# A change to a kernel

A Trainium2 kernel in Tile. Each change is traced through the code before it is run; then its result is given, and at the end why.

## The inputs

From the reference program:

~~~python
D_MODEL = 1024
BATCH = 1
SEQ = 1024
DEPTH = 1
RET_HEADS = 4
RET_DK = 128
RET_DV = 128
RET_CHUNK = 128
RET_FWD_DECAY_OFFSET = 5.0
RET_BWD_DECAY_OFFSET = 5.5
RET_THETA_BASE = 10000.0
DIFF_HEADS = 4
DIFF_DH = 64
DIFF_DV = 2 * DIFF_DH
Q_BLOCK = 128
N_BUCKETS = 32
MAX_DISTANCE = 128
N_EXPERTS = 16
EXPERT_FF = 1024
CAPACITY_FACTOR = 2
NORM_EPS = 1e-6
RET_QK_W = RET_HEADS * RET_DK
RET_V_W = RET_HEADS * RET_DV
DIFF_QK_W = DIFF_HEADS * DIFF_DH
DIFF_V_W = DIFF_HEADS * DIFF_DV
N_BRANCHES = 2
IN_SIZES = (RET_QK_W, RET_QK_W, RET_V_W, RET_V_W,
            DIFF_QK_W, DIFF_QK_W, DIFF_QK_W, DIFF_QK_W, DIFF_V_W,
            D_MODEL, D_MODEL)
IN_COLS = sum(IN_SIZES)
kernel_name = 'hybrid_retention_diffattn_ec_moe'
_drawn_inputs = setup_inputs
def setup_inputs(seed: int = 0) -> dict:
    key = jax.random.key(seed)
    ks = jax.random.split(key, 24)
    f32 = jnp.float32
    nrm = lambda k, shape, s: jax.random.normal(k, shape, f32) * s
    gain = lambda k, shape: 1.0 + 0.02 * jax.random.normal(k, shape, f32)
    L, D = DEPTH, D_MODEL
    return {
        'x': nrm(ks[0], (BATCH, SEQ, D), 1.0),
        'c': nrm(ks[1], (BATCH, D), 1.0),
        'w_ada': nrm(ks[2], (L, D, 6 * D), D ** -0.5),
        'b_ada': nrm(ks[3], (L, 6 * D), 0.01),
        'norm_mix_g': gain(ks[4], (L, D)),
        'w_in': nrm(ks[5], (L, D, IN_COLS), D ** -0.5),
        'ret_gn_g': gain(ks[6], (L, RET_V_W)),
        'diff_subln_g': gain(ks[7], (L, DIFF_DV)),
        'lambda_q1': nrm(ks[8], (L, DIFF_DH), 0.1),
        'lambda_k1': nrm(ks[9], (L, DIFF_DH), 0.1),
        'lambda_q2': nrm(ks[10], (L, DIFF_DH), 0.1),
        'lambda_k2': nrm(ks[11], (L, DIFF_DH), 0.1),
        'w_ret_out': nrm(ks[12], (L, RET_V_W, D), RET_V_W ** -0.5),
        'w_diff_out': nrm(ks[13], (L, DIFF_V_W, D), DIFF_V_W ** -0.5),
        'w_o': nrm(ks[14], (L, D, D), D ** -0.5),
        'rel_bias': nrm(ks[15], (N_BUCKETS, DIFF_HEADS), 0.5),
        'norm_ffn_g': gain(ks[16], (L, D)),
        'w_router': nrm(ks[17], (L, D, N_EXPERTS), D ** -0.5),
        'w_exp_gate': nrm(ks[18], (L, N_EXPERTS, D, EXPERT_FF), D ** -0.5),
        'w_exp_up': nrm(ks[19], (L, N_EXPERTS, D, EXPERT_FF), D ** -0.5),
        'w_exp_down': nrm(ks[20], (L, N_EXPERTS, EXPERT_FF, D), EXPERT_FF ** -0.5),
        'final_g': gain(ks[21], (D,)),
    }
def setup_inputs(seed=0):
    import zlib
    import numpy as np
    out = dict(_drawn_inputs(seed))
    spreads = {}
    factors = {'b_ada': 3.06,
     'norm_mix_g': 3.633,
     'ret_gn_g': 4.72,
     'diff_subln_g': 6.559,
     'lambda_q1': 3.116,
     'lambda_k1': 8.0,
     'lambda_q2': 8.0,
     'norm_ffn_g': 3.662,
     'final_g': 2.749}
    for name, (base, spread) in spreads.items():
        noise = np.random.default_rng([zlib.crc32(name.encode()), seed]).standard_normal(out[name].shape)
        drawn = base * np.exp(spread * noise) if base else spread * noise
        out[name] = __import__('jax').numpy.asarray(drawn.astype(out[name].dtype))
    for name, factor in factors.items():
        out[name] = (out[name] * factor).astype(out[name].dtype)
    return out
~~~

## The kernel

This version passes the check below. Parts that the changes do not touch are left out, as marked.

~~~python
import math
from contextlib import ExitStack
import numpy as np
import concourse.bass as bass
import concourse.tile as tile
from concourse import mybir
from concourse._compat import with_exitstack
F32 = mybir.dt.float32
F32R = mybir.dt.float32r
BF = mybir.dt.bfloat16
I32 = mybir.dt.int32
AF = mybir.ActivationFunctionType
OP = mybir.AluOpType
AX = mybir.AxisListType
PSUM = bass.MemoryType.PSUM
# ... lines 16 to 18 left out
NT = 8
# ... lines 20 to 33 left out
def shape_constants():
# ... lines 35 to 55 left out
    oh = np.zeros((32, 2048), _f)
    oh[bucket, np.arange(2047)] = 1.0
# ... lines 58 to 60 left out
    return {"k_tab": t, "k_dec": dec.reshape(128, 512), "k_cs": cs, "k_oh": oh, "k_cand": cand.reshape(128, 1120), "k_id": np.eye(128, dtype=_f)}
def lay_out(w):
    w_in = np.asarray(w["w_in"])[0]
    rq, rk, rv, rg, q1, q2, k1, k2, dv, gr, gd = np.split(
# ... lines 65 to 75 left out
    win = np.concatenate([blocks(pair(q1, q2)), blocks(pair(k1, k2)), wide(dv),
# ... lines 77 to 80 left out
    def col(v, n=8):
        return np.asarray(v).reshape(n, 128).T
    cols = np.concatenate([col(w["c"]), col(w["norm_mix_g"]), col(np.asarray(w["b_ada"])[0, 0:1024]),
# ... lines 84 to 87 left out
    return {
        "x": np.asarray(w["x"])[0], "w_ada": np.asarray(w["w_ada"])[0], "w_in": win, "w_out": wout,
        "w_o": np.asarray(w["w_o"])[0], "cols": cols, "lam": lam, "rows": rows,
        "gn": np.asarray(w["ret_gn_g"]), "rel_bias": np.asarray(w["rel_bias"]),
# ... lines 92 to 96 left out
def encoder_block(ctx: ExitStack, tc: tile.TileContext, a, out, lim=99, tap=None):
    nc = tc.nc
    V, A, G, T, SY = nc.vector, nc.scalar, nc.gpsimd, nc.tensor, nc.sync
    ctx.enter_context(tc.manual_schedule())
    def r32(ap):
        return ap.bitcast(F32)
    def mm(o, l, r, start, stop):
        T.matmul(o, l, r, start=start, stop=stop)
    def mm3(o, lh, ll, rh, rl, start, stop):
        mm(o, lh, rh, start, False)
        mm(o, lh, rl, False, False)
        mm(o, ll, rh, False, stop)
    def split(hi, lo, src):
        A.activation(hi, src, AF.Copy)
        V.tensor_tensor(lo, src, r32(hi), op=OP.subtract)
    def bcast_rows(ap, n=128):
        return bass.AP(tensor=ap.tensor, offset=ap.offset, ap=[[0, n]] + [list(d) for d in ap.ap[1:]])
    def rsqrt(pool, v, n, tg):
# ... lines 115 to 118 left out
        V.tensor_scalar(i[:], i[:], -1.0, float(0x5F3759DF), op0=OP.mult, op1=OP.add)
# ... lines 120 to 122 left out
        for s in range(3):
# ... lines 124 to 128 left out
            V.scalar_tensor_tensor(y[:], t[:], 1.5, r, op0=OP.add, op1=OP.mult)
            r = y[:]
        return y
    def rms(pool, q, tg):
        v = pool.tile([128, 1], F32, name=tg + "_v", bufs=2)
        V.tensor_scalar(v[:], q, 1.0 / D, EPS, op0=OP.mult, op1=OP.add)
        y = pool.tile([128, 1], F32, name=tg + "_y", bufs=2)
        A.activation(y[:], v[:], AF.Sqrt)
        m = pool.tile([128, 1], F32, name=tg + "_m", bufs=2)
        V.tensor_scalar(m[:], v[:], -0.5, None, op0=OP.mult)
        V.reciprocal(y[:], y[:])
        V.scalar_tensor_tensor(m[:], y[:], m[:], y[:], op0=OP.mult, op1=OP.mult)
        V.scalar_tensor_tensor(y[:], m[:], 1.5, y[:], op0=OP.add, op1=OP.mult)
        return y
    clock = [0]
    later = []
    def defer(n, f):
        later.append((clock[0] + n, f))
# ... lines 147 to 155 left out
    cp = ctx.enter_context(tc.tile_pool(name="cp", bufs=1))
    dp = ctx.enter_context(tc.tile_pool(name="dp", bufs=1, space=DRAM))
# ... lines 158 to 172 left out
    class Weights:
# ... lines 174 to 176 left out
        def ring(self, pool, tag, n):
            self.rings.append((pool, tag, n, []))
        def load(self):
            while self.loads < len(src):
                for pool, tag, n, q in self.rings:
                    if len(q) < n:
                        break
                    if q[0] < self.splits:
                        q.pop(0)
# ... lines 186 to 188 left out
                q.append(self.loads)
# ... lines 190 to 193 left out
        def split_to(self, n):
            while self.splits < min(n, self.loads):
                i = self.splits
                h = ws.tile([128, 1024], F32R, name="hi", bufs=HL)
                l = ws.tile([128, 1024], F32R, name="lo", bufs=HL)
                split(h[:], l[:], self.raw.pop(i)[:])
# ... lines 200 to 204 left out
        def take(self, n=1):
            self.held = self.taken
            self.split_to(self.held + HL)
            r = [self.hl.pop(self.taken + i) for i in range(n)]
            self.taken += n
            return r
    W = Weights()
    W.ring(ws, "raw", 2)
    cols = cp.tile([128, 33], F32, name="cols")
    SY.dma_start(cols[:], a["cols"])
    idt = cp.tile([128, 128], F32, name="idt")
    SY.dma_start(idt[:], a["k_id"])
    ident = idt[:]
    tab = cp.tile([128, C_N], F32, name="tab")
    aff = cp.tile([128, 8, 16], F32, name="aff")
    ones = cp.tile([128, 128], F32, name="ones")
    V.memset(ones[:], 1.0)
# ... lines 222 to 225 left out
    us = dp.tile([4, 2048], F32, name="us")
# ... lines 227 to 237 left out
    hctx = ctx.enter_context(ExitStack())
    hp = hctx.enter_context(tc.tile_pool(name="hp", bufs=1))
    hH = hp.tile([128, 8, 1024], F32R, name="hH")
    hL = hp.tile([128, 8, 1024], F32R, name="hL")
    pctx = ctx.enter_context(ExitStack())
    pp = pctx.enter_context(tc.tile_pool(name="pp", bufs=2, space=PSUM))
    RIGHT = "right"
    sctx = ctx.enter_context(ExitStack())
    sp = sctx.enter_context(tc.tile_pool(name="sp", bufs=1, side=RIGHT))
    sc = cp.tile([128, 8], F32, name="sc")
    A.activation(sc[:], cols[:, 0:8], AF.Silu)
    b1p = cp.tile([128, 8], F32, name="b1p")
    V.tensor_scalar(b1p[:], cols[:, 24:32], 1.0, None, op0=OP.add)
    wa = {}
    def load_wa(j):
        w = sp.tile([128, 8, 2, 128], F32, name="wada", bufs=3)
        for m in range(2):
            SY.dma_start(w[:, :, m, :], a["w_ada"][:, m * 1024 + j * 128:m * 1024 + (j + 1) * 128]
                         .rearrange("(k p) c -> p k c", p=128))
        wa[j] = w
    xT = sp.tile([128, 8, 1024], F32, name="xT")
# ... lines 259 to 270 stand in the diff
        for u in range(2):
            p = pp.tile([128, 4, 128], F32, name="t")
            for k in range(4):
                T.transpose(p[:, k, :], x[:, (u * 4 + k) * 128:(u * 4 + k + 1) * 128], ident)
            o = xT[:, u * 4:u * 4 + 4, t * 128:(t + 1) * 128]
            if u:
# ... lines 277 to 346 stand in the diff
    done = []
    def finish():
        while done:
            done.pop(0)()
    def proj_T(evac):
        (hi, lo), = W.take()
        for half in range(2):
            s = slice(half * 512, half * 512 + 512)
            p = pp.tile([128, 512], F32, name="mm")
            for g in range(4):
                if g == 0:
                    finish()
                for k in range(g * 2, g * 2 + 2):
                    c = slice(k * 128, k * 128 + 128)
                    mm3(p[:], hi[:, c], lo[:, c], hH[:, k, s], hL[:, k, s], k == 0, k == 7)
                if g == 3:
                    done.append(lambda p=p, half=half: evac(p, half))
                yield
    def proj_N(evac):
        hl2 = W.take(2)
        for t2 in range(4):
            p = pp.tile([128, 2, 256], F32, name="mm")
            for u in range(2):
                s = slice((t2 * 2 + u) * 128, (t2 * 2 + u) * 128 + 128)
                for g in range(2):
                    if u == 0 and g == 0:
                        finish()
                    for k in range(g * 4, g * 4 + 4):
                        hi, lo = hl2[g]
                        c = slice((k % 4) * 256, (k % 4) * 256 + 256)
                        mm3(p[:, u, :], hH[:, k, s], hL[:, k, s], hi[:, c], lo[:, c], k == 0, k == 7)
                    if u and g:
                        done.append(lambda p=p, t2=t2: evac(p, t2))
                    yield
    def evac_qk(i):
        f = 0.125 if i < 4 else 1.0
        dst = qs if i < 4 else ks
        def go(p, half):
            oh_ = evp.tile([128, 512], F32R, name="ev0")
            ol_ = evp.tile([128, 512], F32R, name="ev1")
            A.activation(oh_[:], p[:], AF.Copy, scale=f)
            V.scalar_tensor_tensor(ol_[:], p[:], f, r32(oh_[:]), op0=OP.mult, op1=OP.subtract)
            s = slice(half * 512, half * 512 + 512)
            def st():
                SY.dma_start(r32(dst[i % 4, 0, :, s]), r32(oh_[:]))
                SY.dma_start(r32(dst[i % 4, 1, :, s]), r32(ol_[:]))
            defer(2, st)
        return go
    def evac_v(c):
        def go(p, t2):
            oh_ = evp.tile([128, 2, 256], F32R, name="ev0")
            ol_ = evp.tile([128, 2, 256], F32R, name="ev1")
            split(oh_[:], ol_[:], p[:])
            def st():
                for l, o in ((0, oh_), (1, ol_)):
                    SY.dma_start(r32(vs[l, t2 * 256:(t2 + 1) * 256, c * 256:(c + 1) * 256])
                                 .rearrange("(t p) c -> p t c", p=128), r32(o[:]))
            defer(2, st)
        return go
    tiles = {}
    def evac_r(n, c):
        def go(p, t2):
            o = evp.tile([128, 2, 256], F32, name="ev0")
            if n in "vg":
                A.activation(o[:], p[:], AF.Copy)
            else:
                f = KSCALE if n == "k" else 1.0
                t1 = evp.tile([128, 2, 2, 2, 64], F32, name="ev1")
                for u in range(2):
                    t = t2 * 2 + u
                    px = p[:, u, :].rearrange("p (h d) -> p h d", h=4)
                    cb = tiles["cst"][:, t, None, 0:64].to_broadcast([128, 4, 64])
                    sb = tiles["cst"][:, t, None, 64:128].to_broadcast([128, 4, 64])
                    V.scalar_tensor_tensor(o[:, u, :].rearrange("p (h d) -> p h d", h=4), px, f, cb,
                                           op0=OP.mult, op1=OP.mult)
                    V.scalar_tensor_tensor(t1[:, u].rearrange("p h f d -> p (h f) d"), px, f, sb,
# ... lines 423 to 430 stand in the diff
    def gen_d():
        for i in range(3):
            for half in range(2):
                evac_qk(i)(pa[i][half], half)
                tick()
        for i in range(3, 8):
            yield from proj_T(evac_qk(i))
        for c in range(2):
            yield from proj_N(evac_v(c))
        for c in range(2):
            yield from proj_N(evac_r("v", c))
# ... lines 442 to 463 stand in the diff
        ls = sp.tile([128, 2], F32, name="ls")
        lj = sp.tile([128, 64], F32, name="lj")
        nlam = cp.tile([128, 1], F32, name="nlam")
        tiles["nlam"] = nlam
        def load_w(m, k2):
            w = sp.tile([128, 2, 1024], F32, name="wada", bufs=3)
            SY.dma_start(w[:], a["w_ada"][k2 * 256:(k2 + 1) * 256, (m + 2) * 1024:(m + 3) * 1024]
                         .rearrange("(k p) c -> p k c", p=128))
            return w
        order = [(m, k2) for m in range(4) for k2 in range(4)]
        wq = [load_w(*o) for o in order[:2]]
        yield
        for u in range(2):
            V.scalar_tensor_tensor(lj[:], lt[:, 2 * u], 1.0, lt[:, 2 * u + 1], op0=OP.mult, op1=OP.mult,
                                   accum_out=ls[:, u:u + 1])
        A.activation(ls[:], ls[:], AF.Exp)
        V.tensor_tensor(nlam[:], ls[:, 1:2], ls[:, 0:1], op=OP.subtract)
        V.tensor_scalar(nlam[:], nlam[:], -LAM_INIT, None, op0=OP.add)
        for m in range(4):
            ac = sp.tile([128, 1024], F32, name="ac2", bufs=2)
            br = sp.tile([1, 1024], F32, name="br")
            SY.dma_start(br[:], a["rows"][m:m + 1, :])
            for k2 in range(4):
                w = wq.pop(0)
                n = m * 4 + k2 + 2
                if n < 16:
                    wq.append(load_w(*order[n]))
                for u in range(2):
                    k = k2 * 2 + u
                    if k == 0:
                        V.tensor_scalar(ac[:], w[:, 0], sc[:, 0:1], None, op0=OP.mult)
                    else:
                        V.scalar_tensor_tensor(ac[:], w[:, u], sc[:, k:k + 1], ac[:], op0=OP.mult, op1=OP.add)
                yield
            yield
            for u in range(2):
                p = pp.tile([128, 512], F32, name="t")
                mm(p[0:1, :], ones[:, 0:1], ac[:, u * 512:(u + 1) * 512], True, True)
                V.tensor_tensor(br[:, u * 512:(u + 1) * 512], p[0:1, :], br[:, u * 512:(u + 1) * 512], op=OP.add)
            yield
            SY.dma_start(modrow[m:m + 1, :], br[:])
    def weave(main, side, nm, ns):
        i = j = 0
        for _ in main:
            i += 1
            tick()
            while j < ns and j * nm < i * ns:
                j += 1
                tick()
                if next(side, side) is side:
                    j = ns
        for _ in side:
# ... lines 516 to 522 stand in the diff
    nlam = tiles["nlam"]
    if lim < 2:
        return
    actx = ctx.enter_context(ExitStack())
    ap_ = actx.enter_context(tc.tile_pool(name="ap", bufs=1, side=RIGHT))
    cst = tiles["cst"] = ap_.tile([128, 8, 128], F32, name="cst")
    def gen_attn():
        hd, qd = {}, {}
        def load_h(h):
            strip = ap_.tile([128, 1920], F32, name="strip", bufs=1)
            SY.dma_start(strip[:], bass.AP(tensor=bs.tensor, offset=bs.offset + h * 128 * 2047 + 127,
                                           ap=[[2046, 128], [1, 1920]]))
            kk = []
            for s in range(2):
                kt = ap_.tile([128, 1024], F32R, name="kt", bufs=3)
                SY.dma_start(r32(kt[:]), r32(bass.AP(tensor=ks.tensor,
                             offset=ks.offset + h * 262144 + s * 65536, ap=[[131072, 2], [1024, 64], [1, 1024]])))
                kk.append(kt)
            hd[h] = (strip, kk)
        def load_v(h):
            vh = ap_.tile([128, 8, 128], F32R, name="vh")
            vl = ap_.tile([128, 8, 128], F32R, name="vl")
            for l, v in ((0, vh), (1, vl)):
                SY.dma_start(r32(v[:]), r32(vs[l, :, h * 128:(h + 1) * 128]).rearrange("(t p) c -> p t c", p=128))
            hd[h] += (vh, vl)
        def load_q(h, q2):
            qq = []
            for l in range(2):
                q = ap_.tile([128, 2, 256], F32R, name="qt%d" % l, bufs=2)
                for s in range(2):
                    SY.dma_start(r32(q[:, s]), r32(bass.AP(
                        tensor=qs.tensor, offset=qs.offset + h * 262144 + l * 131072 + s * 65536 + q2 * 256,
                        ap=[[0, 2], [1024, 64], [1, 256]])))
                qq.append(q)
            qd[h, q2] = qq
        load_h(0)
        load_q(0, 0)
        load_v(0)
        SY.dma_start(cst[:], a["k_cs"])
        def scores(i):
            h, q2, b = i
            qb = q2 * 2 + b
            strip, kk = hd[h][:2]
            qq = qd[h, q2]
            ps = []
            for s in range(2):
                p = pp.tile([128, 1024], F32, name="big")
                for f in range(2):
                    for l in range(2):
                        mm(p[:, f * 512:(f + 1) * 512], qq[l][:, s, b * 128:(b + 1) * 128],
# ... lines 573 to 617 stand in the diff
            p = pp.tile([128, 512], F32, name="t")
            for k in range(8):
                ah, al = at[h, q2][k // 4]
                mm3(p[:, 0:256], vh[:, k], vl[:, k], ah[:, k % 4], al[:, k % 4], k == 0, k == 7)
            y = ap_.tile([128, 256], F32, name="y")
            A.activation(y[:], p[:, 0:256], AF.Copy)
            defer(2, lambda: SY.dma_start(yds[h, :, q2 * 256:(q2 + 1) * 256], y[:]))
        its = [(h, q2, b) for h in range(4) for q2 in range(4) for b in range(2)]
# ... lines 626 to 631 stand in the diff
                if b == 1 and n + 1 < 32:
# ... lines 633 to 653 stand in the diff
                yield from proj_N(evac_r(n, c))
    weave(gen_r(), gen_attn(), 96, 99)
    finish()
    flush()
    actx.close()
    if lim < 3:
        return
    rctx = ctx.enter_context(ExitStack())
    rp = rctx.enter_context(tc.tile_pool(name="rp", bufs=1, side=RIGHT))
    def gen_ret():
        gsub = rp.tile([128, 1], F32, name="gsub")
        V.tensor_scalar(gsub[:], cols[:, 32:33], 1.0 - LAM_INIT, None, op0=OP.mult)
        dec = rp.tile([128, 512], F32, name="dec")
        gnb = rp.tile([128, 512], F32, name="gnb")
        st = [rp.tile([128, 4, 2, 128], F32, name="st%d" % n) for n in range(8)]
        sf = rp.tile([128, 4, 128], F32, name="sf")
        ys = [(h, slice(f * 512, f * 512 + 512)) for h in range(4) for f in range(2)]
        def load_y(u):
            h, c = ys[u]
            y = rp.tile([128, 512], F32, name="lq", bufs=2)
            SY.dma_start(y[:], yds[h, :, c])
# ... lines 675 to 678 left out
        for u in range(8):
# ... lines 680 to 682 left out
            A.activation(y[:], y[:], AF.Square)
            yield
            p = pp.tile([128, 512], F32, name="t")
            mm(p[0:1, :], ones[:, 0:1], y[:], True, True)
            sr = rp.tile([1, 512], F32, name="lg", bufs=2)
            A.activation(sr[:], p[0:1, :], AF.Copy)
            defer(2, lambda u=u, sr=sr: SY.dma_start(ssd[0:1, u * 512:(u + 1) * 512], sr[:]))
            yield
        def norm_scale():
# ... lines 692 to 695 left out
            V.tensor_scalar(sm_[:], sm_[:], 1.0 / 128, EPS, op0=OP.mult, op1=OP.add)
# ... lines 697 to 734 left out
        for n in range(7, -1, -1):
# ... lines 736 to 739 left out
            for f, cc in ((0, C_KDF), (1, C_KDB)):
                G.tensor_tensor(vd[:, :, f, :], v3, tab[:, cc:cc + 4, None].to_broadcast([128, 4, 128]), op=OP.mult)
            kh = rp.tile([128, 512], F32R, name="kh")
            kl = rp.tile([128, 512], F32R, name="kl")
            split(kh[:], kl[:], o["k"][:])
# ... lines 745 to 750 left out
            split(vh[:], vl[:], vd[:].rearrange("p h f e -> p h (f e)"))
            next(side, None)
            yield
            p = pp.tile([128, 4, 2, 128], F32, name="big")
            for h in range(4):
                c = slice(h * 128, h * 128 + 128)
                mm3(p[:, h].rearrange("p f e -> p (f e)"), kh[:, c], kl[:, c], vh[:, h], vl[:, h], True, True)
            next(side, None)
            yield
            A.activation(st[n][:, :, 0, :], p[:, :, 0, :], AF.Copy)
            if n:
                for h in range(4):
                    V.scalar_tensor_tensor(st[n - 1][:, h, 1, :], st[n][:, h, 1, :], GB128[h], p[:, h, 1, :],
                                           op0=OP.mult, op1=OP.add)
        for _ in side:
            yield
        def last(n, y):
            p = pp.tile([128, 4, 128], F32, name="t")
            for h in range(4):
                T.transpose(p[:, h, :], y[:, h, :], ident)
            yo = rp.tile([128, 4, 128], F32, name="yo")
            A.activation(yo[:], p[:], AF.Copy)
            defer(2, lambda: SY.dma_start(yrs[:, :, n * 128:(n + 1) * 128].rearrange("h e c -> e h c"), yo[:]))
        prev = None
        for n in range(8):
# ... lines 776 to 778 left out
            for x in "kq":
                p = pp.tile([128, 4, 128], F32, name="t")
                for h in range(4):
                    T.transpose(p[:, h, :], o[x][:, h * 128:(h + 1) * 128], ident)
                th[x] = rp.tile([128, 4, 128], F32R, name="th" + x)
                tl[x] = rp.tile([128, 4, 128], F32R, name="tl" + x)
                split(th[x][:], tl[x][:], p[:])
# ... lines 786 to 788 left out
            for f, sr in ((0, sf[:]), (1, st[n][:, :, 1, :])):
                split(sth[:, :, f * 128:f * 128 + 128], stl[:, :, f * 128:f * 128 + 128], sr)
            yield
            p = pp.tile([128, 4, 128], F32, name="t")
            for h in range(4):
                mm3(p[:, h, :], th["k"][:, h], tl["k"][:, h], th["q"][:, h], tl["q"][:, h], True, True)
            sm = rp.tile([128, 512], F32, name="vd")
            V.tensor_tensor(sm[:], p[:].rearrange("p h c -> p (h c)"), dec[:], op=OP.mult)
            if n < 7:
                for h in range(4):
                    V.scalar_tensor_tensor(sf[:, h, :], sf[:, h, :], GF128[h], st[n][:, h, 0, :],
                                           op0=OP.mult, op1=OP.add)
# ... lines 801 to 803 left out
            split(sh[:], sl[:], sm[:])
            vh = rp.tile([128, 512], F32R, name="kh")
            vl = rp.tile([128, 512], F32R, name="kl")
            split(vh[:], vl[:], o["v"][:])
# ... lines 808 to 810 left out
            pc = pp.tile([128, 4, 2, 128], F32, name="big")
            for h in range(4):
                mm3(pc[:, h].rearrange("p f e -> p (f e)"), th["q"][:, h], tl["q"][:, h], sth[:, h], stl[:, h],
                    True, True)
            sg = rp.tile([128, 512], F32, name="sg")
            A.activation(sg[:], o["g"][:], AF.Sigmoid)
            G.tensor_tensor(sg[:], sg[:], o["g"][:], op=OP.mult)
            G.tensor_tensor(sg[:], sg[:], gnb[:], op=OP.mult)
            yield
            pi = pp.tile([128, 4, 128], F32, name="t")
            for h in range(4):
                c = slice(h * 128, h * 128 + 128)
                mm3(pi[:, h, :], sh[:, c], sl[:, c], vh[:, c], vl[:, c], True, True)
            y = rp.tile([128, 4, 128], F32, name="y", bufs=2)
            A.activation(y[:], pi[:], AF.Copy)
            yield
            for f, cc in ((0, C_QDF), (1, C_QDB)):
                for h in range(4):
                    V.scalar_tensor_tensor(y[:, h, :], pc[:, h, f, :], tab[:, cc + h:cc + h + 1], y[:, h, :],
                                           op0=OP.mult, op1=OP.add)
# ... lines 831 to 839 left out
            V.tensor_scalar(ve[:], mv[:, :, 1], EPS, None, op0=OP.add)
            r = rsqrt(rp, ve[:], 4, "gr")
            yield
            for h in range(4):
                V.tensor_scalar(y[:, h, :], y[:, h, :], mv[:, h, 0:1], r[:, h:h + 1], op0=OP.subtract, op1=OP.mult)
            G.tensor_tensor(y[:], y[:], sg[:].rearrange("p (h e) -> p h e", h=4), op=OP.mult)
# ... lines 846 to 850 left out
    def evac_g(i):
        def go(p, half):
            o = evp.tile([128, 512], F32, name="ev0")
            A.activation(o[:], p[:], AF.Sigmoid)
            defer(2, lambda: SY.dma_start(gts[i, :, half * 512:half * 512 + 512], o[:]))
# ... lines 856 to 859 left out
    def load_br(half):
        s = slice(half * 512, half * 512 + 512)
        for nm, sr in (("r", yrs), ("d", ydn)):
# ... lines 863 to 865 left out
            for u in range(2):
                raw = op1.tile([128, 2, 512], F32, name="yraw", bufs=2)
                SY.dma_start(raw[:], sr[u * 2:u * 2 + 2, :, s].rearrange("h e c -> e h c"))
                raws.append(raw)
            yield
            yield
            for u in range(2):
                split(hh[:, u * 2:u * 2 + 2], ll[:, u * 2:u * 2 + 2], raws[u][:])
# ... lines 874 to 892 left out
    weave(gen_g(), gen_side(), 126, 145)
# ... lines 894 to 906 left out
    W.ahead()
    e1 = ctx.enter_context(tc.tile_pool(name="e1", bufs=1))
    pp = ctx.enter_context(tc.tile_pool(name="pq", bufs=1, space=PSUM))
# ... lines 910 to 914 left out
    def rows_in():
# ... lines 916 to 918 left out
        gf = op2.tile([128, 1024], F32, name="xr", bufs=2)
# ... lines 920 to 922 left out
    def out_tile(t, ps, quick):
        E2 = V if quick else G
        rows = slice(t * 128, (t + 1) * 128)
        xr = op2.tile([128, 1024], F32, name="xr", bufs=2)
        SY.dma_start(xr[:], a["x"][rows, :])
        x1 = op2.tile([128, 1024], F32, name="x1", bufs=2)
        V.tensor_tensor(x1[:], ps[:], ga1[:], op=OP.mult)
        yield 1
        E2.tensor_tensor(x1[:], x1[:], xr[:], op=OP.add)
        yield 0 if quick else 2
        sq = op2.tile([128, 1], F32, name="sq", bufs=2)
        A.activation(xr[:], x1[:], AF.Square, accum_out=sq[:])
        SY.dma_start(acc[rows, :], x1[:])
        yield 1
        V.tensor_scalar(sq[:], sq[:], 1.0 / D, EPS, op0=OP.mult, op1=OP.add)
# ... lines 938 to 941 left out
        E2.tensor_tensor(h2[:], h2[:], B2[:], op=OP.add)
# ... lines 943 to 945 left out
        for w in range(2):
            p = pp.tile([128, 4, 128], F32, name="t", bufs=2)
            for k in range(4):
                T.transpose(p[:, k, :], h2[:, (w * 4 + k) * 128:(w * 4 + k + 1) * 128], ident)
            A.activation(h2T[:, w * 4:w * 4 + 4, :], p[:], AF.Copy)
        yield 1
        p = pp.tile([128, 512], F32, name="t", bufs=2)
        for k in range(8):
            mm(p[:, 0:16], h2T[:, k, :], wrt[:, k, :], k == 0, k == 7)
# ... lines 955 to 960 left out
        A.activation(ex[:], p[:, 0:16], AF.Exp, bias=mx[:], accum_out=z[:])
# ... lines 962 to 964 left out
    def step_tails():
        for e in list(tails):
# ... lines 967 to 969 left out
            while True:
                n = next(e[0], None)
                if n is None:
# ... lines 973 to 979 left out
    for half in range(2):
        mh = op1.tile([128, 8, 512], F32R, name="mh")
        ml = op1.tile([128, 8, 512], F32R, name="ml")
        def merge(j, p):
            g = gq.pop((half, j))
            V.tensor_tensor(g[:], p[:], g[:], op=OP.mult)
            G.tensor_tensor(g[:, 0], g[:, 0], g[:, 1], op=OP.add)
            return g
        def merge2(j, g):
            split(mh[:, j], ml[:, j], g[:, 0])
        m1, m2 = [], []
        for j in range(8):
            (hi, lo), = W.take()
            p = pp.tile([128, 2, 512], F32, name="big", bufs=3)
            if j < 7:
                load_gates(half, j + 1)
            for u, nm in enumerate("rd"):
                for k in range(4):
                    c = slice((u * 4 + k) * 128, (u * 4 + k + 1) * 128)
                    mm3(p[:, u], hi[:, c], lo[:, c], br[nm][0][:, k], br[nm][1][:, k], k == 0, k == 3)
                if u == 0 and m1:
                    jj, pp_ = m1.pop()
                    m2.append((jj, merge(jj, pp_)))
                elif u and m2:
                    merge2(*m2.pop())
                step_tails()
                if j == 0 and u == 0:
                    W.load()
            m1.append((j, p))
            if half == 0 and j == 2:
                gf = rows_in()
            if half == 0 and j == 4:
                V.scalar_tensor_tensor(A2[:], A2[:], 1.0, gf[:], op0=OP.add, op1=OP.mult)
                W.ring(e1, "eraw", 10)
                W.load()
        jj, pp_ = m1.pop()
# ... lines 1016 to 1019 left out
        for tg in range(2):
            ps = [pp.tile([128, 1024], F32, name="big", bufs=3) for u in range(2)]
            for k in range(8):
                (hi, lo), = W.take()
                for u in range(2):
                    c = slice((tg * 2 + u) * 128, (tg * 2 + u) * 128 + 128)
                    for f in range(2):
                        w = slice(f * 512, f * 512 + 512)
                        mm3(ps[u][:, w], mh[:, k, c], ml[:, k, c], hi[:, w], lo[:, w], k == 0, k == 7)
# ... lines 1029 to 1031 left out
            for u in range(2):
                t = half * 4 + tg * 2 + u
                tails.append([out_tile(t, ps[u], t >= 6), u])
# ... lines 1035 to 1045 left out
    ep = ctx.enter_context(tc.tile_pool(name="ep", bufs=1, side=RIGHT))
    W.ring(ep, "eraw2", 11)
    W.load()
    W.ahead()
# ... lines 1050 to 1057 left out
    V.tensor_copy(onb[:], ones[:])
    for it in range(10):
# ... lines 1060 to 1064 left out
        p = pp.tile([128, 512], F32, name="t", bufs=2)
        for g in range(8):
            mm(p[:, 0:112], onb[:], cm[:, g].rearrange("p j e -> p (j e)"), g == 0, g == 7)
# ... lines 1068 to 1071 left out
        V.tensor_reduce(ji[:], cn[:].rearrange("p j e -> p e j"), axis=AX.X, op=OP.add)
# ... lines 1073 to 1083 left out
    V.tensor_tensor(m2[0][:, :, 6:13, :], ge[:, :, 1:8, :], ge[:, :, 0:7, :], op=OP.add)
    V.tensor_tensor(m2[1][:, :, 5:13, :], m2[0][:, :, 5:13, :], m2[0][:, :, 3:11, :], op=OP.add)
    V.tensor_tensor(m2[0][:, :, 5:13, :], m2[1][:, :, 5:13, :], m2[1][:, :, 1:9, :], op=OP.add)
    p = pp.tile([128, 512], F32, name="t", bufs=2)
    mm(p[:, 0:256], tri[:], ge[:].rearrange("p f g e -> p (f g e)"), True, False)
    mm(p[:, 0:256], onb[:], m2[0][:, :, 4:12, :], False, False)
    mm(p[:, 128:256], onb[:], m2[0][:, 0, 12:13, :].to_broadcast([128, 8, 16]), False, True)
# ... lines 1091 to 1093 left out
    slot = tkp.tile([128, 128], F32, name="slot")
    V.scalar_tensor_tensor(s2[:], p[:, 128:256], -4096.0, gef[:, 1], op0=OP.add, op1=OP.mult)
    V.scalar_tensor_tensor(s1[:], p[:, 0:128], -4096.0, gef[:, 0], op0=OP.add, op1=OP.mult)
    V.scalar_tensor_tensor(slot[:], s1[:], 4096.0, s2[:], op0=OP.add, op1=OP.add)
    pay = tkp.tile([128, 8, 16, 5], BF, name="pay")
    G.tensor_copy(pay[:, :, :, 0], tab[:, C_G:C_G + 8, None].to_broadcast([128, 8, 16]))
    G.tensor_copy(pay[:, :, :, 1], tab[:, C_PIDX:C_PIDX + 1, None].to_broadcast([128, 8, 16]))
    G.tensor_copy(pay[:, :, :, 2], aff[:])
    af1 = tkp.tile([128, 8, 16], F32, name="af1")
    G.tensor_tensor(af1[:], aff[:], pay[:, :, :, 2], op=OP.subtract)
    G.tensor_copy(pay[:, :, :, 3], af1[:])
    G.tensor_tensor(af1[:], af1[:], pay[:, :, :, 3], op=OP.subtract)
    G.tensor_copy(pay[:, :, :, 4], af1[:])
# ... lines 1107 to 1109 left out
    def pick(e, eng):
        o = ep.tile([128, 8, 128], BF, name="oh", bufs=2)
# ... lines 1112 to 1115 left out
        p = pp.tile([128, 512], F32, name="t", bufs=2)
        for g in range(8):
            mm(p[:, 0:5], o[:, g], pay[:, g, e, :], g == 0, g == 7)
# ... lines 1119 to 1121 left out
        V.scalar_tensor_tensor(ix[:], s[:, 0:1], 128.0, s[:, 1:2], op0=OP.mult, op1=OP.add)
        V.tensor_tensor(s[:, 6:7], s[:, 3:4], s[:, 4:5], op=OP.add)
        V.tensor_tensor(s[:, 7:8], s[:, 2:3], s[:, 6:7], op=OP.add)
        IX[e], GT[e] = ix, s
        XG[e] = ep.tile([128, 1024], F32, name="xg", bufs=2)
        G.indirect_dma_start(out=XG[e][:], out_offset=None, in_=h2s[:],
                             in_offset=bass.IndirectOffsetOnAxis(ap=ix[:, :1], axis=0))
    def turn(sr, nm, into, e):
        h = ep.tile([128, 8, 128], F32R, name=nm + "h", bufs=2)
        l = ep.tile([128, 8, 128], F32R, name=nm + "l", bufs=2)
        for w in range(2):
            p = pp.tile([128, 4, 128], F32, name="t", bufs=2)
            for k in range(4):
                T.transpose(p[:, k, :], sr[:, (w * 4 + k) * 128:(w * 4 + k + 1) * 128], ident)
            split(h[:, w * 4:w * 4 + 4], l[:, w * 4:w * 4 + 4], p[:])
        into[e] = h, l
    def product(get, at):
        p = pp.tile([128, 1024], F32, name="big", bufs=3)
        xx = get()
        for k in range(8):
            for f in at.get(k, ()):
                f()
            (hi, lo), = W.take()
            for f in range(2):
                s = slice(f * 512, f * 512 + 512)
                mm3(p[:, s], xx[0][:, k], xx[1][:, k], hi[:, s], lo[:, s], k == 0, k == 7)
        return p
    def silu(e, p):
        AC[e] = ep.tile([128, 1024], F32, name="ac", bufs=2)
        A.activation(AC[e][:], p[:], AF.Silu)
    def times(e, p):
        V.tensor_tensor(AC[e][:], p[:], AC[e][:], op=OP.mult)
    def scatter(e, p):
        y = ep.tile([128, 1024], F32, name="yo", bufs=2)
        V.scalar_tensor_tensor(y[:], p[:], GT[e][:, 7:8], ga2[:], op0=OP.mult, op1=OP.mult)
        G.indirect_dma_start(out=acc[:], out_offset=bass.IndirectOffsetOnAxis(ap=IX[e][:, :1], axis=0),
                             in_=y[:], in_offset=None, compute_op=OP.add)
# ... lines 1159 to 1161 left out
    turn(XG[0], "x", X, 0)
    nxt = pick(1, G)
    pg = product(lambda: X[0], {1: [lambda: next(nxt, None)], 4: [lambda: next(nxt, None)]})
    pd = None
    for e in range(NE):
        more = e + 1 < NE
        at = {0: [lambda: silu(e, pg)]}
        if e == 0:
            at[1] = at.pop(0)
        if pd is not None:
            at.setdefault(1, []).append(lambda: scatter(e - 1, pd))
        if more:
            at.setdefault(5, []).append(lambda: turn(XG[e + 1], "x", X, e + 1))
# ... lines 1175 to 1187 left out
    for t in range(8):
        xo.append(ep.tile([128, 1024], F32, name="eraw2", bufs=11))
# ... lines 1190 to 1196 left out
    for t in range(8):
        r2 = f_sum(t + 1) if t < 7 else None
# ... lines 1199 to 1222 left out
~~~

## The check

Each version is built for the chip and then run in the instruction-level simulator with its race detector on. The run must end, and the outputs must be finite and agree with the reference within bounds. A version can fail by a data race, a semaphore race, a deadlock, NaN or inf, wrong values, a read of memory that it has not written, or a refusal by the build. The simulator fills memory that was never written with NaN and refuses most reads of bytes that still belong to an earlier tile. Tile gives a tile its slot at its first write; tiles of one tag take their slots in the order in which the code first writes them, while other ready work may be reordered; a deadlock over slots is found when the kernel is built.

## Change 1, to the kernel above

~~~diff
--- before.py
+++ after.py
@@ -259,12 +259,12 @@
     ssq = sp.tile([128, 8], F32, name="ssq")
     xt = {}
     def load_x(t):
-        xt[t] = sp.tile([128, 1024], F32, name="xt", bufs=3)
+        xt[t] = sp.tile([128, 1024], F32, name="xt", bufs=4)
         SY.dma_start(xt[t][:], a["x"][t * 128:(t + 1) * 128, :])
+    ssy = {}
     def x_sum(t):
         junk = sp.tile([128, 1024], F32, name="ac2", bufs=2)
         A.activation(junk[:], xt[t][:], AF.Square, accum_out=ssq[:, t:t + 1])
-        return rms(sp, ssq[:, t:t + 1], "xr")
     def x_turn(t, r):
         x = xt[t]
         V.tensor_scalar(x[:], x[:], r[:], None, op0=OP.mult)
@@ -277,70 +277,89 @@
                 A.activation(o, p[:], AF.Copy)
             else:
                 V.tensor_copy(o, p[:])
-    for t in range(3):
+    XB = 4
+    for t in range(XB):
         load_x(t)
-    r = x_sum(0)
+    x_sum(0)
+    x_sum(1)
+    r = rms(sp, ssq[:, 0:1], "xr")
     for t in range(NT):
-        r2 = x_sum(t + 1) if t + 1 < NT else None
+        if t + 2 < NT:
+            x_sum(t + 2)
+        r2 = rms(sp, ssq[:, t + 1:t + 2], "xr") if t + 1 < NT else None
         x_turn(t, r)
         r = r2
-        if t + 3 < NT:
-            load_x(t + 3)
-        elif t == 5:
+        if t + XB < NT:
+            load_x(t + XB)
+        elif t == 4:
             W.load()
             load_wa(0)
-        else:
-            load_wa(t - 5)
-    first = W.take(3)
+        elif t < 7:
+            load_wa(t - 4)
+    rb = sp.tile([32, 4], F32, name="rb")
+    SY.dma_start(rb[:], a["rel_bias"])
     SY.dma_start(tab[:], a["k_tab"])
+    for u in range(4):
+        if u % 2 == 0:
+            uo = sp.tile([4, 1024], F32, name="xt", bufs=4)
+        oh = sp.tile([32, 512], F32, name="oh")
+        SY.dma_start(oh[:], a["k_oh"][:, u * 512:(u + 1) * 512])
+        p = pp.tile([128, 512], F32, name="t")
+        mm(p[0:4, :], rb[:], oh[:], True, True)
+        A.activation(uo[:, u % 2 * 512:(u % 2 + 1) * 512], p[0:4, :], AF.Copy)
+        if u % 2:
+            SY.dma_start(us[:, u // 2 * 1024:(u // 2 + 1) * 1024], uo[:])
     A1 = cp.tile([128, 8], F32, name="A1")
     B1 = cp.tile([128, 8], F32, name="B1")
     wac = {}
-    def products(j, g):
-        if g == 0:
-            wac[j] = [sp.tile([128, 2, 128], F32, name="ac", bufs=4) for u in range(2)]
-        w, ac = wa[j], wac[j]
-        for k in range(g * 4, g * 4 + 4):
+    def products(j):
+        ac = wac[j] = [sp.tile([128, 2, 128], F32, name="ac", bufs=4) for u in range(2)]
+        w = wa[j]
+        for k in range(8):
             if k < 2:
-                V.tensor_scalar(ac[k][:], w[:, k], sc[:, k:k + 1], None, op0=OP.mult)
+                A.activation(ac[k][:], w[:, k], AF.Copy, scale=sc[:, k:k + 1])
             else:
                 V.scalar_tensor_tensor(ac[k % 2][:], w[:, k], sc[:, k:k + 1], ac[k % 2][:], op0=OP.mult, op1=OP.add)
-        if g:
-            V.tensor_tensor(ac[0][:], ac[0][:], ac[1][:], op=OP.add)
+        V.tensor_tensor(ac[0][:], ac[0][:], ac[1][:], op=OP.add)
+    def rows_sum(j):
+        p = pp.tile([128, 4, 128], F32, name="t")
+        for m in range(2):
+            mm(p[:, 0, m:m + 1], wac[j][0][:, m, :], ones[:, 0:1], True, True)
+        return p
     pa = [[None] * 2 for i in range(3)]
     pa[0] = [pp.tile([128, 512], F32, name="mm") for u in range(2)]
-    pa[0] = [p[:] for p in pa[0]]
     for i in range(1, 3):
         p = pp.tile([128, 2, 512], F32, name="big")
         pa[i] = [p[:, 0], p[:, 1]]
-    products(0, 0)
-    products(0, 1)
+    products(0)
+    load_wa(3)
+    ps = rows_sum(0)
+    first = None
     for j in range(8):
-        p = pp.tile([128, 4, 128], F32, name="t")
-        for m in range(2):
-            mm(p[:, 0, m:m + 1], wac[j][0][:, m, :], ones[:, 0:1], True, True)
-        if j < 7:
-            products(j + 1, 0)
-        V.tensor_tensor(B1[:, j:j + 1], p[:, 0, 0:1], cols[:, 16 + j:17 + j], op=OP.add)
-        V.tensor_scalar(A1[:, j:j + 1], p[:, 0, 1:2], b1p[:, j:j + 1], cols[:, 8 + j:9 + j],
+        V.tensor_tensor(B1[:, j:j + 1], ps[:, 0, 0:1], cols[:, 16 + j:17 + j], op=OP.add)
+        V.tensor_scalar(A1[:, j:j + 1], ps[:, 0, 1:2], b1p[:, j:j + 1], cols[:, 8 + j:9 + j],
                         op0=OP.add, op1=OP.mult)
         for u in range(2):
             s = slice(u * 512, u * 512 + 512)
             A.activation(xT[:, j, s], xT[:, j, s], AF.Identity, scale=A1[:, j:j + 1], bias=B1[:, j:j + 1])
             A.activation(hH[:, j, s], xT[:, j, s], AF.Copy)
         if j < 7:
-            products(j + 1, 1)
-        if j + 3 < 8:
-            load_wa(j + 3)
+            products(j + 1)
+        if j + 4 < 8:
+            load_wa(j + 4)
+        if first is None:
+            first = W.take(3)
         for u in range(2):
             s = slice(u * 512, u * 512 + 512)
-            V.tensor_tensor(hL[:, j, s], xT[:, j, s], r32(hH[:, j, s]), op=OP.subtract)
+            (G if u else V).tensor_tensor(hL[:, j, s], xT[:, j, s], r32(hH[:, j, s]), op=OP.subtract)
+        if j < 7:
+            ps = rows_sum(j + 1)
         c = slice(j * 128, j * 128 + 128)
         for u in range(2):
             s = slice(u * 512, u * 512 + 512)
             for i in range(3):
                 hi, lo = first[i]
-                mm3(pa[i][u], hi[:, c], lo[:, c], hH[:, j, s], hL[:, j, s], j == 0, j == 7)
+                mm3(pa[i][u][:], hi[:, c], lo[:, c], hH[:, j, s], hL[:, j, s], j == 0, j == 7)
     if tap:
         for j in range(8):
             SY.dma_start(tap["hT"][j], xT[:, j, :])
@@ -423,8 +442,8 @@
                                            op0=OP.mult, op1=OP.mult)
                 ox = o[:].rearrange("p u (h f d) -> p (u h) f d", h=2, f=2)
                 tx = t1[:].rearrange("p u h f d -> p (u h) f d")
-                V.tensor_tensor(ox[:, :, 0], ox[:, :, 0], tx[:, :, 1], op=OP.subtract)
-                V.tensor_tensor(ox[:, :, 1], ox[:, :, 1], tx[:, :, 0], op=OP.add)
+                G.tensor_tensor(ox[:, :, 0], ox[:, :, 0], tx[:, :, 1], op=OP.subtract)
+                G.tensor_tensor(ox[:, :, 1], ox[:, :, 1], tx[:, :, 0], op=OP.add)
             defer(2, lambda: SY.dma_start(rs[n][t2 * 256:(t2 + 1) * 256, c * 256:(c + 1) * 256]
                                           .rearrange("(t p) c -> p t c", p=128), o[:]))
         return go
@@ -442,22 +461,6 @@
     def spread(h):
         SY.dma_start(bs[h], bass.AP(tensor=us.tensor, offset=us.offset + h * 2048, ap=[[0, 128], [1, 2047]]))
     def gen_mod():
-        rb = sp.tile([32, 4], F32, name="rb")
-        SY.dma_start(rb[:], a["rel_bias"])
-        for u in range(4):
-            if u % 2 == 0:
-                uo = sp.tile([4, 1024], F32, name="xt", bufs=3)
-            oh = sp.tile([32, 512], F32, name="oh")
-            SY.dma_start(oh[:], a["k_oh"][:, u * 512:(u + 1) * 512])
-            yield
-            p = pp.tile([128, 512], F32, name="t")
-            mm(p[0:4, :], rb[:], oh[:], True, True)
-            A.activation(uo[:, u % 2 * 512:(u % 2 + 1) * 512], p[0:4, :], AF.Copy)
-            if u % 2:
-                defer(2, lambda u=u, uo=uo: SY.dma_start(us[:, u // 2 * 1024:(u // 2 + 1) * 1024], uo[:]))
-        yield
-        yield
-        yield
         spread(0)
         lt = sp.tile([128, 4, 64], F32, name="lt")
         SY.dma_start(lt[:], bass.AP(tensor=a["lam"].tensor, offset=a["lam"].offset, ap=[[0, 128], [64, 4], [1, 64]]))
@@ -516,7 +519,7 @@
             j += 1
             tick()
         print("steps", i, j) if lim < 99 else None
-    weave(gen_d(), gen_mod(), 96, 36)
+    weave(gen_d(), gen_mod(), 90, 30)
     finish()
     flush()
     sctx.close()
@@ -573,45 +576,43 @@
                            kk[s][:, f * 512:(f + 1) * 512], l == 0, l == 1)
                 ps.append(p)
             return ps
-        def soft(i, ps):
+        def soft(i, s, p):
             h, q2, b = i
             qb = q2 * 2 + b
             strip = hd[h][0]
-            pr = []
-            for s in range(2):
-                e = ap_.tile([128, 1024], F32, name="e", bufs=5)
-                m = ap_.tile([128, 1], F32, name="m", bufs=4)
-                V.tensor_tensor_reduce(e[:], ps[s][:], strip[:, 896 - 128 * qb:1920 - 128 * qb], scale=1.0,
-                                       scalar=-3.0e38, op0=OP.add, op1=OP.max, accum_out=m[:])
-                V.tensor_scalar(m[:], m[:], -1.0, None, op0=OP.mult)
-                z = ap_.tile([128, 1], F32, name="z", bufs=4)
-                A.activation(e[:], e[:], AF.Exp, bias=m[:], accum_out=z[:])
-                pr.append((e, z))
-            return pr
+            e = ap_.tile([128, 1024], F32, name="e", bufs=5)
+            m = ap_.tile([128, 1], F32, name="m", bufs=4)
+            V.tensor_tensor_reduce(e[:], p[:], strip[:, 896 - 128 * qb:1920 - 128 * qb], scale=1.0,
+                                   scalar=-3.0e38, op0=OP.add, op1=OP.max, accum_out=m[:])
+            V.tensor_scalar(m[:], m[:], -1.0, None, op0=OP.mult)
+            return e, m
+        def expo(em):
+            e, m = em
+            z = ap_.tile([128, 1], F32, name="z", bufs=4)
+            A.activation(e[:], e[:], AF.Exp, bias=m[:], accum_out=z[:])
+            return e, z
         def combine(pr):
             rr = []
             for s, (e, z) in enumerate(pr):
                 r = ap_.tile([128, 1], F32, name="r", bufs=4)
                 V.reciprocal(r[:], z[:])
-                if s:
-                    V.tensor_tensor(r[:], r[:], nlam[:], op=OP.mult)
                 rr.append(r)
+            V.tensor_tensor(rr[1][:], rr[1][:], nlam[:], op=OP.mult)
             (e0, _), (e1, _) = pr
-            V.tensor_scalar(e0[:], e0[:], rr[0][:], None, op0=OP.mult)
+            A.activation(e0[:], e0[:], AF.Copy, scale=rr[0][:])
             V.scalar_tensor_tensor(e0[:], e1[:], rr[1][:], e0[:], op0=OP.mult, op1=OP.add)
             return e0
         at = {}
-        def turn(i, e0):
+        def turn(i, e0, u):
             h, q2, b = i
-            if b == 0:
+            if b == 0 and u == 0:
                 at[h, q2] = [[ap_.tile([128, 4, 256], F32R, name="at%d" % l, bufs=3) for l in range(2)]
                              for u in range(2)]
-            for u in range(2):
-                p = pp.tile([128, 4, 128], F32, name="t")
-                for k in range(4):
-                    T.transpose(p[:, k, :], e0[:, (u * 4 + k) * 128:(u * 4 + k + 1) * 128], ident)
-                o = slice(b * 128, b * 128 + 128)
-                split(at[h, q2][u][0][:, :, o], at[h, q2][u][1][:, :, o], p[:])
+            p = pp.tile([128, 4, 128], F32, name="t")
+            for k in range(4):
+                T.transpose(p[:, k, :], e0[:, (u * 4 + k) * 128:(u * 4 + k + 1) * 128], ident)
+            o = slice(b * 128, b * 128 + 128)
+            split(at[h, q2][u][0][:, :, o], at[h, q2][u][1][:, :, o], p[:])
         def pv(i):
             h, q2, _ = i
             vh, vl = hd[h][2:4]
@@ -626,6 +627,10 @@
         soon = {}
         for n in range(34):
             i = its[n] if n < 32 else None
+            if n >= 2 and its[n - 2][2]:
+                pv(its[n - 2])
+                if its[n - 2][1:] == (3, 1) and i:
+                    load_v(i[0])
             if i:
                 h, q2, b = i
                 ps = scores(i)
@@ -633,21 +638,21 @@
                     load_q(*its[n + 1][:2])
             yield
             if i:
-                pr = soft(i, ps)
+                e0, e1 = soft(i, 0, ps[0]), soft(i, 1, ps[1])
+                e0 = expo(e0)
+            if 1 <= n <= 32:
+                for u in range(2):
+                    turn(its[n - 1], soon[n - 1], u)
+            if i:
+                e1 = expo(e1)
                 if (q2, b) == (0, 0) and h < 3:
                     spread(h + 1)
                 if (q2, b) == (3, 1) and h < 3:
                     load_h(h + 1)
             yield
-            if n >= 2 and its[n - 2][2]:
-                pv(its[n - 2])
-                if its[n - 2][1:] == (3, 1) and n < 32:
-                    load_v(h)
-            if 1 <= n <= 32:
-                turn(its[n - 1], soon.pop(n - 1))
             yield
             if i:
-                soon[n] = combine(pr)
+                soon[n] = combine((e0, e1))
     def gen_r():
         for n in "kqg":
             for c in range(2):
~~~

### Trace

1. Hunks in order.
 - Tag `xt` goes from 3 to 4 slots, `x_sum` no longer calls `rms`, and an unused `ssy` is added.
 - The norm loop runs the sums two tiles ahead, and the `us` build moves here from `gen_mod`.
 - `products` runs in one piece with its first two terms on ScalarE. `rows_sum` uses PSUM tag `t`, `W.take(3)` moves to j == 0, half of `hL` goes to GpSimd, and `load_wa` runs at j+4.
 - `evac_r`: two rotary operations move to GpSimd.
 - `gen_mod` loses the `us` code, and `weave` counts become 90, 30.
 - Attention: `soft` is split into `soft` and `expo`, `combine` scales on ScalarE, `turn` takes `u`, and `pv` with `load_v` moves to the top of the trip.

2. `xt` ring.
 - `load_x(0..3)` fills slots 0 to 3. At t=0 `x_sum(2)` and `rms` of column 1 run, then `x_turn(0)`, then `load_x(4)` into slot 0 behind those readers.
 - At t=3, `x_sum(5)` reads the tile loaded at t=1, and `load_x(7)` goes out. At t=5 `x_sum(7)` finds it loaded. At t=6 only `rms` of column 7 remains, and t=7 has neither.
 - Column t+1 of `ssq` was written by `x_sum` one trip earlier, or before the loop for t=0.
 - `xr_y` has two slots and holds r and r2, exactly two live. The next `rms` comes after `x_turn(t, r)` has been issued.

3. `wada` ring, three slots.
 - t=4 loads wa[0] and the raw weights, t=5 wa[1], t=6 wa[2]; t=7 matches no branch.
 - `load_wa(3)` reuses wa[0] after `products(0)`. At j=0 `load_wa(4)` reuses wa[1] after `products(1)`; at j=3 `load_wa(7)` reuses wa[4] after `products(4)`.
 - Every tile is loaded before its `products`, and every reuse follows the reader in program order.

4. Moved `us` code.
 - `rb` is loaded before the first `mm`, whose shapes are [32,4] and [32,512] into [4,512].
 - `oh` has one slot, so each load waits for the preceding matmul, which is already issued.
 - `uo` is the ninth and tenth `xt` tile, reusing the slots of xt[4] and xt[5]; their last readers are the transposes in `x_turn`. Both 512-column halves are written before the store of 1024 columns.
 - Could `spread(0)` read `us` unwritten, now that the three yields are gone? Both stores, covering columns 0 to 2047, are emitted before `gen_mod` starts. The read names `us.tensor`, so the tracked write-to-read dependence supplies the completion wait. The Trainium skill's DMA page requires that semaphore wait, since a shared queue does not order two DMAs.

5. `products` and `rows_sum`.
 - `ac` has four slots: wac[0] and wac[1] fill them. `products(2)` at j=1 reuses wac[0], read by `rows_sum(0)` before the j loop. Within a call k=0 then k=1 gives the first writes in ring order.
 - Is `A.activation(..., AF.Copy, scale=sc[:, k:k + 1])` legal? The skill's ScalarE page gives scale as an immediate or a [128,1] pointer operand, whichever table is read. Both tensors are [128,2,128] in SBUF.
 - The first `rows_sum` precedes trip 0, and `rows_sum(j + 1)` precedes the B1/A1 reads of trip j+1. Two `t` slots suffice for one live tile and the next.
 - Both of its matmuls use start and touch columns 0 and 1; the second clears bits, not data, so column 0 stays intact.

6. In-order engines around `first = W.take(3)`.
 - At j=0 the order is V B1/A1, A on xT, products(1) on A and V, `load_wa(4)`, the splits, then `hL`.
 - SyncE may hold further raw loads behind `load_wa(4)`. That waits only for `products(1)`, issued earlier and depending on wa[1], already queued. Two raws were queued at t=4.
 - The tail of `split_to` is left out; the printed `take` still holds three items, and `first` is used by every j before the next `take`. No wait seen points forward.

7. GpSimd operands.
 - `hL` half u=1 reads `xT` and `hH` and writes `hL`, all SBUF; VectorE writes the disjoint half. Its F32R destination dtype is what VectorE used.
 - In `evac_r`, PSUM `px` remains on VectorE; `ox` and `tx` come from `evp` tiles. The first operation changes only half 0 from tx 1, the second only half 1 from tx 0, so no input is spoiled.
 - Each core handles the same partitions in both, and the deferred store depends on both writes.

8. `pa[0]` now holds tiles and the others APs; `pa[i][u][:]` and `p[:]` in `evac_qk` take either. The `big` halves are separate 2 KiB banks.
 PSUM totals 2+2+4 = 8 banks, unchanged.

9. `gen_mod` now yields 1 + 4·6 = 25 times, below 30, and `weave` drains what remains. `nlam` is therefore written before attention.

10. Attention by hand.
 - n=0: scores, soft, expo, combine. n=1: scores(1), soft twice, expo of e0, `turn(its[0], ...)` for both u, expo of e1, combine. n=2: its[0] has b=0, so no `pv`; `turn(1)` completes `at`. n=3: `pv(its[1])`, then `turn(2)` allocates the next `at`.
 - `at0` and `at1` have three slots. The new u=0 pair takes the third; the new u=1 pair needs one released by `pv`, issued at the top of this trip. First writes go u=0 then u=1.
 - `e` has five slots: e(n,0) is tile 2n, and soft(n+2) asks for a slot for tile 2n+5. The last reader of e(n,0) is `turn(n)` in trip n+1. Keeping `soon` entries adds no reader.
 - `m`, `z` and `r` have four slots and two uses per trip, consumed within the trip.

11. Head change and end.
 - n=7: both `soft` calls read `strip` before `load_h(1)` overwrites it. `kt` slot 0 is reused after scores(7).
 - n=9: `pv(its[7])`, then `load_v(1)`, since i[0]=1; hd[1] exists from n=7. First use is `pv(its[9])` at n=11.
 - n=32: `turn(its[31], soon[31])`. n=33: `pv(its[31])`, with i None so no load.
 - `y` has one slot; its store is deferred two ticks, and the next `pv` is six yields away, so the reader is emitted before the rewrite.

12. `combine` multiplies rr[1] by `nlam`, scales e0 by rr[0] on ScalarE, then adds e1·rr[1]: the same formula. `expo` of each s uses its own m, and the `Exp` output feeds z as before.

13. Space: `sp` grows by one 4096-byte slot, while `oh` and `rb` were already there. The sizes of `ws`, `evp` and `tab` are left out, so the total cannot be formed.

14. Weighing: no ring, read or queue order was found to fail. The riskiest new access is the `at` reuse after moving `pv`, closed by `pv(its[n - 2])` standing ahead of `turn` in the same trip. What remains is the unprinted space total. The forecast is a pass.

Verdict before the run: it passes the check (chance of passing: 83 in 100).

### Result

The version passed the check.

## Why change 1 passed

A near version deadlocked:

~~~text
DeadlockException: Deadlock detected!
Tile wada_331 (needed by I-332, InstDMACopy from kernel.py::255) is waiting for a slot of tag 'wada' (without tag= or offset=, a tile's tag is its name) of pool 'sp' (bufs=3); all of that tag's slots are held by wada_263, wada_290, wada_315.
If the tiles on a line above must be live at the same time, raise bufs= for their tag or give some of them another tag.
  line 1225, in kernel: r = run_bass_kernel_spmd(build(arrays), [arrays], core_ids=[0])
  line 1215, in build: with tile.TileContext(nc) as tc:
~~~

From that version to this one:

~~~diff
--- before.py
+++ after.py
@@ -295,5 +295,5 @@
             W.load()
             load_wa(0)
-        else:
+        elif t < 7:
             load_wa(t - 4)
     rb = sp.tile([32, 4], F32, name="rb")
@@ -333,4 +333,5 @@
         pa[i] = [p[:, 0], p[:, 1]]
     products(0)
+    load_wa(3)
     ps = rows_sum(0)
     first = None
~~~

The place most easily broken is the fourth `wada` tile. `w = sp.tile([128, 8, 2, 128], F32, name="wada", bufs=3)` has three slots, and trips t=4, 5 and 6 fill them with wa[0], wa[1] and wa[2]. Here `elif t < 7:` issues nothing at t=7, and `load_wa(3)` follows `products(0)`, the reader that frees wa[0].

In the near version, `else:` also ran `load_wa(t - 4)` at t=7, asking for wa[3] before any `products`. The message shows it: wada_331 waits while wada_263, wada_290 and wada_315 hold all slots.

The message names the slot wait, not the whole cycle. The likely cycle runs through the in-order queues. The `rb` and `oh` loads stand behind wa[3] on SyncE. The `uo` copy on ScalarE needs them through the matmul. The first two operations of `products(0)` are ScalarE activations queued behind that copy, and wa[0] is not free until `products(0)` ends. In the passing order the `rb` and `oh` loads precede `load_wa(3)` on SyncE.

The deciding rule, a slot request that must not stand ahead, on an in-order queue, of what its release needs, comes from the code and the message.

On a chip. No chip run of this version is shown, and a pass in the simulator leaves that open.

The trace in hindsight. Step 3 decided it: it counted three slots, found that t=7 "matches no branch", and put `load_wa(3)` after `products(0)`. It stopped at program order and did not follow the path that makes the place vital: `rb` and `oh` on SyncE, `uo` on ScalarE, then `products(0)`. Step 14 named the `at` reuse as riskiest, while the near run points to `wada`.

Step 6 rested partly on left-out lines of `split_to`, and step 13 on unprinted sizes. The pass settles for the checker the space total, the three items of `take`, and the `us` ordering of step 4.

To carry over. When a change moves loads and other work ahead of the first reader of a full ring, check that no load needing a freed slot is queued before DMAs on the same queue that the freeing reader's engine must first wait for.
